# A change to a kernel

A Trainium2 kernel in Tile for eight cores. Each change is traced through the code before it is run; then its result is given, and at the end why.

## The inputs

From the reference program:

~~~python
D_MODEL = 2048
BATCH = 1
SEQ = 256
DEPTH = 1
CHUNK = 64
EPS = 1e-6
MIX_WIDTH = D_MODEL
RET_HEAD_DIM = 128
RET_WIDTH = MIX_WIDTH // 2
RET_HEADS = RET_WIDTH // RET_HEAD_DIM
ROPE_BASE = 10000.0
SWA_HEAD_DIM = 64
SWA_WIDTH = MIX_WIDTH - RET_WIDTH
SWA_HEADS = SWA_WIDTH // SWA_HEAD_DIM
SWA_GQA_RATIO = 8
SWA_KV_HEADS = SWA_HEADS // SWA_GQA_RATIO
SWA_WINDOW = 128
WINDOW_CHUNKS = SWA_WINDOW // CHUNK
RET_COLS = 4 * RET_WIDTH
SWA_Q_COLS = SWA_HEADS * SWA_HEAD_DIM
SWA_KV_COLS = SWA_KV_HEADS * SWA_HEAD_DIM
SWA_COLS = SWA_Q_COLS + 2 * SWA_KV_COLS
IN_COLS = RET_COLS + SWA_COLS
D_FF = ((8 * D_MODEL // 3 + 255) // 256) * 256
CONV_WIDTH = 3
NEG_INF = -1e30
kernel_name = "hybrid_retention_swa_sink_convglu"
_drawn_inputs = setup_float32
def setup_float32(seed: int = 0) -> dict:
    key = jax.random.key(0)
    ks = jax.random.split(key, 13)
    f32 = jnp.float32
    nrm = lambda k, shape: jax.random.normal(k, shape, f32)
    return {
        "x": nrm(ks[0], (BATCH, SEQ, D_MODEL)),
        "ln1": 1.0 + 0.02 * nrm(ks[1], (DEPTH, D_MODEL)),
        "w_in": nrm(ks[2], (DEPTH, D_MODEL, IN_COLS)) * D_MODEL ** -0.5,
        "b_swa": 0.02 * nrm(ks[3], (DEPTH, SWA_COLS)),
        "ret_gn": 1.0 + 0.02 * nrm(ks[4], (DEPTH, RET_WIDTH)),
        "sinks": nrm(ks[5], (DEPTH, SWA_HEADS)),
        "w_out": nrm(ks[6], (DEPTH, MIX_WIDTH, D_MODEL)) * MIX_WIDTH ** -0.5,
        "ln2": 1.0 + 0.02 * nrm(ks[7], (DEPTH, D_MODEL)),
        "w_ffn_in": nrm(ks[8], (DEPTH, D_MODEL, 2 * D_FF)) * D_MODEL ** -0.5,
        "conv_w": nrm(ks[9], (DEPTH, CONV_WIDTH, D_FF)) * CONV_WIDTH ** -0.5,
        "conv_b": 0.02 * nrm(ks[10], (DEPTH, D_FF)),
        "w_ffn_out": nrm(ks[11], (DEPTH, D_FF, D_MODEL)) * D_FF ** -0.5,
        "ln_f": 1.0 + 0.02 * nrm(ks[12], (D_MODEL,)),
    }
def setup_float32(seed=0):
    import zlib
    import numpy as np
    out = dict(_drawn_inputs(seed))
    spreads = {}
    factors = {'ln1': 2.961,
     'b_swa': 12.85,
     'ret_gn': 6.66,
     'sinks': 64.0,
     'ln2': 10.507,
     'conv_b': 14.99,
     'ln_f': 8.467}
    for name, (base, spread) in spreads.items():
        noise = np.random.default_rng([zlib.crc32(name.encode()), seed]).standard_normal(out[name].shape)
        drawn = base * np.exp(spread * noise) if base else spread * noise
        out[name] = __import__('jax').numpy.asarray(drawn.astype(out[name].dtype))
    for name, factor in factors.items():
        out[name] = (out[name] * factor).astype(out[name].dtype)
    return out
def setup_inputs():
    return {k: jnp.asarray(v).astype(jnp.bfloat16) for k, v in setup_float32(0).items()}
~~~

## The kernel

This version passes the check below.

~~~python
import contextlib
import ml_dtypes
import numpy as np
import concourse.bass as bass
from concourse import mybir
from concourse.kernels.custom_comms.operand import DstId, remote_transfer
from concourse.libnrt import PhysicalAddress, get_dma_mask_from_physical, logical_to_physical_core_id
ACT = mybir.ActivationFunctionType
ALU = mybir.AluOpType
AXX = mybir.AxisListType.X
BF = mybir.dt.bfloat16
F32 = mybir.dt.float32
R8 = ("core_a", "core_b", "hbm")
C8 = ("hbm", "core_a", "core_b")
EPS = 1e-6
D = 2048
KT = 16
KI = 8
FS = 704
NB = 6
GROUPS = ((0, 128), (128, 64), (192, 64))
def col_block(r):
    return (r % 2) * 4 + r // 2
def input_shard_spec():
    return {
        "x": (None, None, "hbm"),
        "w_in": (None, "hbm", None),
        "ln1": (None, "hbm"),
        "ret_gn": (None, R8),
        "sinks": (None, R8),
        "w_out": (None, None, C8),
        "ln2": (None, C8),
        "conv_w": (None, None, R8),
        "conv_b": (None, R8),
        "w_ffn_out": (None, None, C8),
        "ln_f": (C8,),
    }
def _tables():
    half = 64
    inv = 10000.0 ** (-np.arange(half, dtype=np.float64) / half)
    ang = np.arange(256, dtype=np.float64)[:, None] * inv[None, :]
    cs = np.stack([np.cos(ang), np.sin(ang)], axis=1)
    cs = cs.reshape(2, 128, 2, 64).transpose(1, 0, 2, 3).reshape(128, 256).astype(np.float32)
    lg = np.log1p(-np.exp2(-5.0 - np.arange(8, dtype=np.float64)))
    i = np.arange(128)
    dist = np.abs(i[:, None] - i[None, :])
    ok = (i[:, None] // 64) <= (i[None, :] // 64)
    sc = 128.0 ** -0.5
    diag = np.exp(lg[:, None, None] * dist) * ok * sc
    off = np.exp(lg[:, None, None] * (128 + i[None, None, :] - i[None, :, None])) * sc
    dec = np.concatenate([off, diag], axis=2).astype(np.float32)
    dec = dec.reshape(8 * 128, 256)
    ident = np.eye(128, dtype=np.float32)
    im = np.zeros((2, 772), np.float32)
    im[0, :64] = 1
    im[1, 64:128] = 1
    NEG = -1e30
    m0 = im[:, 128:386].reshape(2, 2, 129)
    m1 = im[:, 386:772].reshape(2, 2, 193)
    m0[0, :, 64:128] = NEG
    m1[0, :, 128:192] = NEG
    m1[1, :, 0:64] = NEG
    return cs, dec, ident, im
def kernel(tc, ins, outs):
    nc = tc.nc
    cs_np, dec_np, id_np, im_np = _tables()
    bf = lambda a: a.astype(ml_dtypes.bfloat16)
    tf_d = nc.inline_tensor(np.concatenate([cs_np, id_np], axis=1), name="tf_tab")
    id_d = nc.inline_tensor(bf(id_np), name="id_tab")
    dec_d = nc.inline_tensor(bf(dec_np), name="dec_tab")
    im_d = nc.inline_tensor(bf(im_np), name="im_tab")
    x = ins["x"]
    w_in = ins["w_in"]
    POOL = mybir.EngineType.Pool
    SYNC = mybir.DependencyInfo(mybir.DependencyClass.Sync, mybir.DependencyReason.DATA)
    with contextlib.ExitStack() as es:
        es.enter_context(tc.manual_schedule(engines={mybir.EngineType.PE, mybir.EngineType.SP, POOL, mybir.EngineType.DVE, mybir.EngineType.Activation}))
        pid_e = nc.tensor.partition_id()
        wp = es.enter_context(tc.sbuf_pool(name="weights", bufs=1))
        cp = es.enter_context(tc.sbuf_pool(name="consts", bufs=1))
        sp = es.enter_context(tc.sbuf_pool(name="acts", bufs=1))
        tp = es.enter_context(tc.sbuf_pool(name="tmp", bufs=2))
        pp = es.enter_context(tc.psum_pool(name="ps", bufs=1))
        def bank(i, shape, dt, name):
            return pp.tile(shape, dt, tag=f"bank{i}", name=name)
        xn = [sp.tile([128, 1024], BF, name=f"xn{h}") for h in range(2)]
        idb_t = cp.tile([128, 128], BF, name="idb")
        idb = idb_t[:]
        vec = cp.tile([8, 128], BF, name="vec")
        nc.sync.dma_start(out=xn[0][:], in_=x[0, 0:128, :])
        nc.scalar.dma_start(out=idb, in_=id_d[:, :])
        nc.sync.dma_start(out=xn[1][:], in_=x[0, 128:256, :])
        nc.scalar.dma_start(out=vec[:], in_=ins["ln1"][0, :].rearrange("(k p) -> k p", p=128))
        pid_sp = nc.sync.partition_id()
        win = wp.tile([128, KI, 6, 256], BF, tag="big", name="win")
        pair = pid_sp // 2
        w_ret = w_in[0, :, 0:4096].rearrange("(k p) (g m c) -> k p g m c", p=128, m=4, c=256)
        w_q = w_in[0, :, 4096:5120].rearrange("(k p) (m c) -> p k m c", p=128, c=256)
        w_kv = w_in[0, :, 5120:5376].rearrange("(k p) c -> p k c", p=128)
        def load_ret(k):
            return win[:, k, 0:4, :], w_ret[k, :, :, bass.ds(pair, 1), :].rearrange("p g m c -> p (g m) c")
        for k0, n in ((0, 2), (2, 2), (4, 4)):
            (nc.sync if k0 else nc.scalar).dma_start(out=win[:, k0 : k0 + n, 5, :], in_=w_kv[:, k0 : k0 + n, :])
            nc.sync.dma_start(out=win[:, k0 : k0 + n, 4, :], in_=w_q[:, k0 : k0 + n, bass.ds(pair, 1), :].rearrange("p k m c -> p (k m) c"))
        for k in range(5):
            dst, src = load_ret(k)
            nc.sync.dma_start(out=dst, in_=src)
        bsr = cp.tile([1, 256], BF, name="bsr")
        im = cp.tile([128, 772], BF, name="im")
        nc.gpsimd.memset(im[:], 0.0)
        snk = cp.tile([2, 2], BF, name="snk")
        gnr = cp.tile([1, 128], BF, name="gnr")
        def small_loads():
            pid = nc.scalar.partition_id()
            nc.scalar.dma_start(out=bsr[:, 0:128], in_=ins["b_swa"][0:1, bass.ds(pid * 128, 128)])
            kvb = ins["b_swa"][0:1, 1024:1280].rearrange("o (a c) -> o a c", a=2)
            nc.scalar.dma_start(out=bsr[:, 128:256].rearrange("p (a c) -> p a c", a=2), in_=kvb[:, :, bass.ds((pid // 4) * 64, 64)])
            nc.scalar.dma_start(out=im[0:2, :], in_=im_d[:, :])
            nc.scalar.dma_start(out=snk[:], in_=ins["sinks"][0, :].partition_broadcast(2))
            nc.scalar.dma_start(out=gnr[:], in_=ins["ret_gn"][0:1, :])
        queue = []
        def later(dst, src):
            queue.append((dst, src))
        gate = []
        def issue(n):
            for dst, src in queue[:n]:
                d = nc.sync.dma_start(out=dst, in_=src)
                for g in gate:
                    tc.add_manual_dep(d.ins, g.ins.name, SYNC, reason="load after an exchange")
                gate.clear()
            del queue[:n]
        for k in range(5, KI):
            later(*load_ret(k))
        tf = cp.tile([128, 384], F32, name="tf")
        later(tf[:], tf_d[:, :])
        cs = tf[:, 0:256].rearrange("p (h a c) -> p h a c", h=2, a=2)
        idf = tf[:, 256:384]
        dec_t = cp.tile([128, 256], BF, name="dec")
        dec = dec_t[:]
        later(dec, dec_d[bass.ds(pid_sp * 128, 128), :])
        masks = [im[:, 128:386].rearrange("p (a b) -> p a b", a=2), im[:, 386:772].rearrange("p (a b) -> p a b", a=2)]
        wo = wp.tile([128, KT, 256], BF, name="wo")
        wout = [(wo[:, k0 : k0 + 4, :], ins["w_out"][0, 128 * k0 : 128 * k0 + 512, :].rearrange("(k p) c -> p k c", p=128)) for k0 in range(0, 16, 4)]
        for q in (2, 3, 0, 1):
            later(*wout[q])
        n_tables = len(queue) - 2
        cvw = cp.tile([4, FS], BF, name="cvw")
        l2r = cp.tile([2, 128], BF, name="l2r")
        lnf = cp.tile([128, 256], BF, name="lnf")
        small = [
            (cvw[0:3, :], ins["conv_w"][0, :, :]),
            (cvw[3:4, :], ins["conv_b"][0:1, :]),
            (l2r[:], ins["ln2"][0, :].rearrange("(k p) -> k p", p=128)),
            None,
            None,
            (lnf[:], ins["ln_f"][:].partition_broadcast(128)),
        ]
        wf = wp.tile([128, KT, 2, FS], BF, name="wf")
        for c0, c1, n in ((0, 384, 2), (384, 704, 4)):
            for k0 in range(0, 16, n):
                for ab in range(2):
                    src = ins["w_ffn_in"][0, 128 * k0 : 128 * (k0 + n), bass.ds(pid_sp * FS + (5632 * ab + c0), c1 - c0)]
                    later(wf[:, k0 : k0 + n, ab, c0:c1], src.rearrange("(k p) c -> p k c", p=128))
        first = queue[n_tables + 2 :]
        del queue[n_tables + 2 :]
        queue.extend(d or first.pop(0) for d in small)
        queue.extend(first)
        wz = cp.tile([128, 512], BF, name="wz")
        nc.vector.memset(wz[:], 0.0)
        def warm(ps, n):
            for _ in range(n):
                nc.tensor.matmul(ps, lhsT=wz[:, 0:128], rhs=wz[:, 0 : ps.shape[1]], start=True, stop=True)
        warm(bank(5, [128, 512], F32, "warm0")[:], 4)
        vt0 = cp.tile([128, 8], F32, name="vt0")
        def rsqrt_into(out, ms):
            return nc.gpsimd.tensor_tensor(out=out, in0=ms, in1=nhalf[:, 0 : ms.shape[1]], op=ALU.pow)
        ssqr = sp.tile([128, 2], F32, name="ssqr")
        precs = sp.tile([128, 2, 256], BF, name="precs")
        prec = [sp.tile([128, 512], BF, name=f"prec{h}") for h in range(2)]
        mixs = sp.tile([128, 2, 128], BF, name="mixs")
        mixr = [sp.tile([128, 128], BF, name=f"mixr{h}") for h in range(2)]
        mixs_all = sp.tile([128, 8, 2, 128], BF, name="mixs_all")
        mixr_all = [sp.tile([128, 8, 128], BF, name=f"mixr_all{h}") for h in range(2)]
        hall = [sp.tile([128, 8, 2, 128], BF, name=f"hall{h}") for h in range(2)]
        sqall = [sp.tile([128, 8], F32, name=f"sqall{h}") for h in range(2)]
        gall = [[sp.tile([128, 8, 2, 128], BF, name=f"gall{h}{i}") for i in range(3)] for h in range(2)]
        fin = [sp.tile([128, 8, 256], BF, name=f"fin{h}") for h in range(2)]
        finq = [sp.tile([128, 24], F32, name=f"finq{h}") for h in range(2)]
        shared = [ssqr, precs, *prec, mixs_all, *mixr_all, *hall, *sqall, *gall[0], *gall[1], *fin, *finq]
        cc = es.enter_context(tc.collective(replica_groups=[list(range(8))], shared_outs=[t[:] for t in shared], sems=19))
        def core_of(arm, rank):
            node = arm.logical - arm.logical % 8
            pa = PhysicalAddress.from_phys(logical_to_physical_core_id(node + rank, 0, trn_type="TRN2"))
            return pa, get_dma_mask_from_physical(arm.pa.phys, pa.phys)
        def to_partner(*sends):
            for arm in tc.SwitchCoreId([POOL], n=128):
                pa, mask = core_of(arm, arm.logical % 8 ^ 1)
                nq = bin(mask).count("1")
                for dst, src, sem in sends:
                    cc.remote_dma_fused(
                        [remote_transfer(dst_ids=[DstId(rid=pa.rid, pnc=pa.pnc)], dma_engine_mask=mask, remote_sem=cc.sems[sem].sem, src=src, dst=dst)]
                    )
            for dst, src, sem in sends:
                cc.wait_inc(cc.sems[sem], nq, acquire=[dst])
        def allgather(dst, src, sem):
            n = cc.remote_dma_broadcast_einops(dst, src, remote_sem=cc.sems[sem], repeat="R p f -> S p R f")
            cc.wait_inc(cc.sems[sem], n, acquire=[dst])
        ssq = sp.tile([128, 2], F32, name="ssq")
        xT = []
        for h in range(2):
            junk = tp.tile([128, 1024], BF, tag="junk", bufs=1, name=f"junk{h}")
            nc.scalar.activation(junk[:], xn[h][:], ACT.Square, accum_out=ssq[:, h : h + 1])
            t = sp.tile([128, KI, 128], BF, name=f"xT{h}")
            for q in range(0, KI, 4):
                ps = bank((7, 6, 5, 7)[2 * h + q // 4], [128, 4, 128], BF, f"xtp{h}{q}")
                for k in range(q, q + 4):
                    nc.tensor.transpose(ps[:, k - q, :], xn[h][:, 128 * k : 128 * k + 128], idb)
                if h == 0 and q == 0:
                    vps = bank(2, [128, 8], BF, "vps")
                    nc.tensor.transpose(vps[:], vec[:], idb[0:8, 0:8])
                    nc.vector.tensor_copy(vt0[:], vps[:])
                nc.vector.tensor_tensor(out=t[:, q : q + 4], in0=ps[:], in1=vt0[:, q : q + 4].unsqueeze(2).to_broadcast([128, 4, 128]), op=ALU.mult)
            xT.append(t)
        small_loads()
        to_partner((ssqr[:], ssq[:], 12))
        ones_r = cp.tile([1, 128], BF, name="ones_r")
        nc.vector.memset(ones_r[:], 1.0)
        ones_b = cp.tile([128, 1], BF, name="ones_b")
        nc.vector.memset(ones_b[:], 1.0)
        ones_f = cp.tile([128, 128], F32, name="ones_f")
        nc.vector.memset(ones_f[:], 1.0)
        nidb = cp.tile([128, 128], BF, name="nidb")
        nc.vector.tensor_scalar(out=nidb[:], in0=idb, scalar1=-1.0, scalar2=None, op0=ALU.mult)
        nhalf = cp.tile([128, 2], F32, name="nhalf")
        nc.vector.memset(nhalf[:], -0.5)
        rs1, rs1e, rs1h = [], [], []
        def row_scales():
            ss1 = sp.tile([128, 2], F32, name="ss1")
            nc.vector.tensor_tensor(out=ss1[:], in0=ssq[:], in1=ssqr[:], op=ALU.add)
            ms1 = sp.tile([128, 2], F32, name="ms1")
            nc.vector.tensor_scalar(out=ms1[:], in0=ss1[:], scalar1=1.0 / D, scalar2=EPS, op0=ALU.mult, op1=ALU.add)
            rsq1 = sp.tile([128, 2], F32, name="rsq1")
            rsqrt_into(rsq1[:], ms1[:])
            rsq1h = sp.tile([128, 2], F32, name="rsq1h")
            nc.vector.tensor_scalar(out=rsq1h[:], in0=rsq1[:], scalar1=0.5, scalar2=None, op0=ALU.mult)
            rs1[:] = [rsq1[:, h : h + 1] for h in range(2)]
            rsq1e = sp.tile([128, 2], F32, name="rsq1e")
            nc.vector.tensor_scalar(out=rsq1e[:], in0=rsq1[:], scalar1=0.125, scalar2=None, op0=ALU.mult)
            rs1e[:] = [rsq1e[:, h : h + 1] for h in range(2)]
            rs1h[:] = [rsq1h[:, h : h + 1] for h in range(2)]
        csr = []
        def rope_table(h):
            c = sp.tile([128, 2, 64], F32, name=f"csr{h}")
            nc.vector.tensor_scalar(out=c[:], in0=cs[:, h], scalar1=rs1[h], scalar2=None, op0=ALU.mult)
            csr.append(c)
        own = (pid_e % 2) * 128
        oth = 128 - own
        kvc = (pid_e // 4) * 64
        P1, P2, PO = [], [], []
        for h in range(2):
            PO.append(bank(3 * h, [128, 4, 128], F32, f"PO_{h}"))
            P2.append(bank(3 * h + 1, [128, 512], F32, f"P2_{h}"))
            P1.append(bank(3 * h + 2, [128, 4, 128], F32, f"P1_{h}"))
        def project_swa(h, k):
            lt, sk = xT[h][:, k, :], dict(skip_group_check=True)
            nc.tensor.matmul(P2[h][:, 256:384], lhsT=lt, rhs=win[:, k, 4, bass.ds(oth, 128)], start=k == 0, stop=k == KI - 1, **sk)
            kv = win[:, k, 5, :].rearrange("p (a c) -> p a c", a=2)
            nc.tensor.matmul(P2[h][:, 128:256], lhsT=lt, rhs=kv[:, :, bass.ds(kvc, 64)], start=False, stop=False, **sk)
            nc.tensor.matmul(P2[h][:, 0:128], lhsT=lt, rhs=win[:, k, 4, bass.ds(own, 128)], start=False, stop=False, **sk)
        def project(h, k):
            nc.tensor.matmul(PO[h][:], lhsT=xT[h][:, k, :], rhs=win[:, k, 0:4, bass.ds(oth, 128)], start=k == 0, stop=k == KI - 1)
        def project_own(h, k):
            nc.tensor.matmul(P1[h][:], lhsT=xT[h][:, k, :], rhs=win[:, k, 0:4, bass.ds(own, 128)], start=k == 0, stop=False, skip_group_check=True)
        psend = []
        bsw = cp.tile([128, 256], BF, name="bsw")
        def send_swa():
            t = sp.tile([128, 2, 256], BF, name="psends")
            gate.append(nc.scalar.copy(t[:, 0, :], P2[0][:, 128:384]))
            gate.append(nc.vector.tensor_copy(t[:, 1, :], P2[1][:, 128:384]))
            to_partner((precs[:], t[:], 17))
        def send(h):
            t = sp.tile([128, 512], BF, name=f"psend{h}")
            src = PO[h][:].rearrange("p g c -> p (g c)")
            gate.append(nc.vector.tensor_copy(t[:], src) if h else nc.scalar.copy(t[:], src))
            psend.append(t)
            if h:
                to_partner(*((prec[i][:], psend[i][:], 13 + i) for i in range(2)))
        def bias_rows():
            bp = bank(7, [128, 256], F32, "bp")
            nc.tensor.matmul(bp[:], lhsT=ones_r[:], rhs=bsr[:], start=True, stop=True)
            nc.vector.tensor_scalar(out=bsw[:, 0:128], in0=bp[:, 0:128], scalar1=0.125, scalar2=None, op0=ALU.mult)
            nc.vector.tensor_copy(bsw[:, 128:256], bp[:, 128:256])
            for h in range(2):
                nc.vector.tensor_copy(masks[h][0:2, :, 128 + 64 * h], snk[:])
        def accumulate_swa(h):
            sk = dict(skip_group_check=True)
            nc.tensor.matmul(P2[h][:, 0:128], lhsT=idb, rhs=precs[:, h, 128:256], start=False, stop=False, **sk)
            nc.tensor.matmul(P2[h][:, 128:256], lhsT=idb, rhs=precs[:, h, 0:128], start=False, stop=True, **sk)
        def accumulate_ret(h):
            nc.tensor.matmul(P1[h][:].rearrange("p g c -> p (g c)"), lhsT=idb, rhs=prec[h][:, 0:512], start=False, stop=True, skip_group_check=True)
        gnc = cp.tile([128, 1], F32, name="gnc")
        vN, kT_r, kT_s, sw = [], [], [], []
        p_sb = [sp.tile([128, 2, 130 + 128 * h], BF, name=f"p_sb{h}") for h in range(2)]
        nc.vector.memset(p_sb[1][:], 0.0)
        qzs = [sp.tile([128, 2, 128], BF, name=f"qz{h}") for h in range(2)]
        for h in range(2):
            nc.vector.memset(qzs[h][:], 0.0)
        gates, tanhs, values = [], [], []
        def retention(h):
            P = P1[h][:].rearrange("p g c -> p (g c)")
            qk = P[:, 0:256].rearrange("p (a b c) -> p (a b) c", a=2, b=2)
            A = tp.tile([128, 2, 2, 64], BF, tag="rA", name=f"rA{h}")
            B = tp.tile([128, 2, 2, 64], BF, tag="rB", name=f"rB{h}")
            f4 = lambda t: t[:].rearrange("p a b c -> p (a b) c")
            v = sp.tile([128, 128], BF, name=f"vN{h}")
            values.append(lambda: nc.scalar.activation(v[:], P[:, 256:384], ACT.Copy, scale=rs1[h]))
            vN.append(v)
            th = tp.tile([128, 128], F32, tag="th", name=f"th{h}")
            tg = tp.tile([128, 128], F32, tag="tg", name=f"tg{h}")
            def tanh_gate():
                nc.scalar.activation(th[:], P[:, 384:512], ACT.Tanh, scale=rs1h[h])
                nc.gpsimd.tensor_scalar(out=tg[:], in0=th[:], scalar1=1.0, scalar2=rs1h[h], op0=ALU.add, op1=ALU.mult)
            tanhs.append(tanh_gate)
            nc.vector.tensor_tensor(out=f4(A), in0=qk, in1=csr[h][:, 0, :].unsqueeze(1).to_broadcast([128, 4, 64]), op=ALU.mult)
            yield "1"
            nc.vector.tensor_tensor(out=f4(B), in0=qk, in1=csr[h][:, 1, :].unsqueeze(1).to_broadcast([128, 4, 64]), op=ALU.mult)
            yield "1b"
            tps = bank((0, 3)[h], [128, 2, 128], F32, f"rtp{h}")
            sk = dict(skip_group_check=True)
            for a in range(2):
                nc.tensor.matmul(tps[:, a, :], lhsT=A[:, a].rearrange("p b c -> p (b c)"), rhs=idb, start=a == 0, stop=False, **sk)
            for a in range(2):
                nc.tensor.matmul(tps[64:128, a, :], lhsT=B[:, a, 0, :], rhs=idb, start=False, stop=a == 1, **sk)
                nc.tensor.matmul(tps[0:64, a, :], lhsT=B[:, a, 1, :], rhs=nidb[:], start=False, stop=a == 1, **sk)
            qkT = sp.tile([128, 2, 128], BF, name=f"qkT{h}")
            nc.scalar.copy(qkT[:], tps[:])
            kT_r.append(qkT)
            yield "3"
            sg = tp.tile([128, 128], F32, tag="sg", name=f"sg{h}")
            gates.append(lambda: nc.vector.tensor_tensor(out=sg[:], in0=P[:, 384:512], in1=tg[:], op=ALU.mult))
            sps = bank((7, 2)[h], [128, 2, 128], F32, f"rs{h}")
            for s in range(h + 1):
                j = s + 1 - h
                nc.tensor.matmul(sps[:, j, :], lhsT=kT_r[s][:, 1, :], rhs=qkT[:, 0, :], start=True, stop=True)
            yield "5"
            pt = tp.tile([128, 2, 128], BF, tag="rpt", name=f"rpt{h}")
            j0 = 1 - h
            nc.vector.tensor_tensor(out=pt[:, j0:, :], in0=sps[:, j0:, :], in1=dec.rearrange("p (a b) -> p a b", a=2)[:, j0:, :], op=ALU.mult)
            yield "6"
            ops = bank((6, 3)[h], [128, 128], F32, f"ro{h}")
            for s in range(h + 1):
                nc.tensor.matmul(ops[:], lhsT=pt[:, s + 1 - h, :], rhs=vN[s][:], start=s == 0, stop=s == h)
            yield "7"
            st = tp.tile([128, 6], F32, tag="bnst", name=f"bnst{h}")
            nc.vector.bn_stats(st[:], ops[:])
            yield "8"
            mv = tp.tile([128, 2], F32, tag="bnmv", name=f"bnmv{h}")
            nc.vector.bn_aggr(mv[:], st[:])
            ve = tp.tile([128, 1], F32, tag="bnve", name=f"bnve{h}")
            nc.gpsimd.tensor_scalar(out=ve[:], in0=mv[:, 1:2], scalar1=EPS, scalar2=None, op0=ALU.add)
            rg = tp.tile([128, 1], F32, tag="bnrg", name=f"bnrg{h}")
            rsqrt_into(rg[:], ve[:])
            yield "8b"
            oc = tp.tile([128, 128], F32, tag="oc", name=f"oc{h}")
            nc.vector.scalar_tensor_tensor(out=oc[:], in0=ops[:], scalar=mv[:, 0:1], in1=sg[:], op0=ALU.subtract, op1=ALU.mult)
            yield "9"
            ro = tp.tile([128, 128], BF, tag="ro", name=f"rout{h}")
            nc.scalar.activation(ro[:], oc[:], ACT.Copy, scale=rg[:])
            yield "10"
            tp2 = bank((7, 2)[h], [128, 128], BF, f"rot2{h}")
            nc.tensor.transpose(tp2[:], ro[:], idb)
            gate.append(nc.vector.tensor_tensor(out=mixr[h][:], in0=tp2[:], in1=gnc[:].to_broadcast([128, 128]), op=ALU.mult))
            yield "11"
        def swa(h):
            P = P2[h]
            s = sp.tile([128, 5, 64], BF, name=f"sw{h}")
            sv = s[:].rearrange("p a b -> p (a b)")
            nc.vector.scalar_tensor_tensor(out=sv[:, 192:320], in0=P[:, 128:256], scalar=rs1[h], in1=bsw[:, 128:256], op0=ALU.mult, op1=ALU.add)
            nc.vector.scalar_tensor_tensor(out=sv[:, 0:128], in0=P[:, 0:128], scalar=rs1e[h], in1=bsw[:, 0:128], op0=ALU.mult, op1=ALU.add)
            nc.vector.tensor_copy(sv[:, 128:192], sv[:, 192:256])
            sw.append(s)
            yield "1"
            tps = bank((6, 7)[h], [128, 2, 128], BF, f"stp{h}")
            nc.tensor.transpose(tps[:, 0, :], sv[:, 0:128], idb)
            tk = tps[:, 1, :]
            nc.tensor.transpose(tk, sv[:, 128:256], idb)
            yield "2"
            kk = sp.tile([128, 128], BF, name=f"skT{h}")
            nc.scalar.copy(kk[:], tk)
            kT_s.append(kk)
            qz = qzs[h]
            nc.scalar.copy(qz[0:64, 0, :], tps[0:64, 0, :])
            nc.scalar.copy(qz[64:128, 1, :], tps[64:128, 0, :])
            yield "3"
            nk = 128 + 64 * h
            sps = bank((1, 4)[h], [128, 2, 256], F32, f"ss{h}")
            for hd in range(2):
                nc.tensor.matmul(sps[:, hd, 0 : nk + 1], lhsT=im[:, 0:128], rhs=masks[h][:, hd, :], start=True, stop=False, skip_group_check=True)
                if h:
                    nc.tensor.matmul(sps[:, hd, 0:64], lhsT=qz[:, hd, :], rhs=kT_s[0][:, 64:128], start=False, stop=False, skip_group_check=True)
                nc.tensor.matmul(sps[:, hd, nk - 128 : nk], lhsT=qz[:, hd, :], rhs=kk[:], start=False, stop=True, skip_group_check=True)
            yield "4"
            nm = tp.tile([128, 2], F32, tag="nm", name=f"nm{h}")
            nc.vector.reduce_max(nm[:], sps[:, :, 0 : nk + 1], axis=AXX, negate=True)
            yield "5"
            den = tp.tile([128, 2], F32, tag="den", name=f"den{h}")
            p = p_sb[h]
            for hd in range(2):
                nc.scalar.activation(p[:, hd, 64 * h : 64 * h + nk + 1], sps[:, hd, 0 : nk + 1], ACT.Exp, bias=nm[:, hd : hd + 1], accum_out=den[:, hd : hd + 1])
            yield "6"
            nb = h + 1
            pps = bank((7, 6)[h], [128, 2, nb, 128], BF, f"ppt{h}")
            pT = tp.tile([128, 2, nb, 128], BF, tag="pT", name=f"pT{h}")
            for hd in range(2):
                for b in range(nb):
                    nc.tensor.transpose(pps[:, hd, b, :], p[:, hd, 128 * b : 128 * b + 128], idb)
            yield "7"
            rd = tp.tile([128, 2], F32, tag="rd", name=f"rd{h}")
            nc.vector.reciprocal(rd[:], den[:])
            nc.vector.tensor_copy(pT[:], pps[:])
            yield "8"
            ops = bank((1, 4)[h], [128, 2, 64], F32, f"so{h}")
            for hd in range(2):
                for b in range(nb):
                    nc.tensor.matmul(ops[:, hd, :], lhsT=pT[:, hd, b, :], rhs=sw[b + h + 1 - nb][:, 4, :], start=b == 0, stop=b == nb - 1)
            yield "9"
            so = tp.tile([128, 2, 64], BF, tag="so", name=f"sout{h}")
            nc.vector.tensor_tensor(out=so[:], in0=ops[:], in1=rd[:].unsqueeze(2).to_broadcast([128, 2, 64]), op=ALU.mult)
            yield "10"
            tp2 = bank((7, 6)[h], [128, 128], BF, f"sot{h}")
            nc.tensor.transpose(tp2[:], so[:].rearrange("p a b -> p (a b)"), idb)
            gate.append(nc.scalar.copy(mixs[:, h, :], tp2[:]))
            yield "11"
        def mix_exchange(h):
            if h:
                nc.scalar.activation(gel[:], wz[:, 0:1], ACT.Gelu)
            allgather(mixr_all[h][:], mixr[h][:], h)
        gel = cp.tile([128, 1], F32, name="gel")
        xcol = (pid_e // 2) * 256
        x1l = [sp.tile([128, 2, 128], BF, name=f"x1l{h}") for h in range(2)]
        x1b = [sp.tile([128, 2, 128], BF, name=f"x1b{h}") for h in range(2)]
        x1n = [sp.tile([128, 256], BF, name=f"x1n{h}") for h in range(2)]
        op = []
        for h in range(2):
            op.append(None)
        def out_proj_swa(h, cb):
            if not cb:
                op[h] = [bank(b, [128, 128], F32, f"op{h}{b}") for b in ((0, 4), (1, 5))[h]]
            ps = op[h][cb]
            nc.tensor.matmul(ps[:], lhsT=xn[h][:, bass.ds(xcol + 128 * cb, 128)], rhs=idb, start=True, stop=False)
            for r in range(8):
                nc.tensor.matmul(ps[:], lhsT=wo[:, 8 + r, 128 * cb : 128 * cb + 128], rhs=mixs_all[:, r, h, :], start=False, stop=False)
        def out_proj_part(h, q):
            cb = q // 4
            for r in range(2 * (q % 4), 2 * (q % 4) + 2):
                nc.tensor.matmul(op[h][cb][:], lhsT=wo[:, r, 128 * cb : 128 * cb + 128], rhs=mixr_all[h][:, r, :], start=False, stop=r == 7)
        def out_proj(h):
            if h:
                for q in range(8):
                    out_proj_part(1, q)
                x1_stats(0, sq0)
            ps = op[h]
            for cb in range(2):
                last = nc.vector.tensor_tensor(out=x1l[h][:, cb, :], in0=ps[cb][:], in1=vt[:, cb : cb + 1].to_broadcast([128, 128]), op=ALU.mult)
            gate.append(last)
            allgather(hall[h][:].rearrange("p r a b -> p r (a b)"), x1l[h][:].rearrange("p a b -> p (a b)"), 2 + h)
            sq = tp.tile([128, 2, 128], BF, tag="x1sq", name=f"x1sq{h}")
            for cb in range(2):
                nc.scalar.activation(sq[:, cb, :], ps[cb][:], ACT.Square)
            for cb in range(2):
                nc.vector.tensor_copy(x1b[h][:, cb, :], ps[cb][:])
            return sq
        def x1_stats(h, sq):
            qs = bank((6, 0)[h], [128, 1], F32, f"qs{h}")
            for cb in range(2):
                nc.tensor.matmul(qs[:], lhsT=sq[:, cb, :], rhs=ones_b[:], start=cb == 0, stop=cb == 1)
            qf = tp.tile([128, 1], F32, tag="qf", name=f"qf{h}")
            gate.append(nc.vector.tensor_copy(qf[:], qs[:]))
            n = cc.remote_dma_broadcast_einops(sqall[h][:].unsqueeze(2), qf[:], remote_sem=cc.sems[4 + h], repeat="R p f -> S p R f")
            cc.wait_inc(cc.sems[4 + h], n, acquire=[sqall[h][:]])
        def x1_natural(h):
            xt = bank((6, 0)[h], [128, 2, 128], BF, f"x1t{h}")
            for cb in range(2):
                nc.tensor.transpose(xt[:, cb, :], x1b[h][:, cb, :], idb)
            nc.vector.tensor_copy(x1n[h][:], xt[:].rearrange("p a b -> p (a b)"))
        vt = cp.tile([128, 26], F32, name="vt")
        nc.vector.memset(vt[:], 0.0)
        def gain_column():
            gp = bank(6, [128, 1], BF, "gp")
            nc.tensor.transpose(gp[:], gnr[:], idb[0:1, 0:1])
            nc.scalar.copy(gnc[:], gp[:])
        def channel_columns():
            vp2 = bank(7, [128, 26], BF, "vp2")
            nc.tensor.transpose(vp2[:, 0:2], l2r[:], idb[0:2, 0:2])
            for b in range(NB):
                w = 128 if b < 5 else 64
                nc.tensor.transpose(vp2[0:w, 2 + 4 * b : 6 + 4 * b], cvw[:, 128 * b : 128 * b + w], idb[0:4, 0:4])
            nc.scalar.copy(vt[:, 0:22], vp2[:, 0:22])
            nc.scalar.copy(vt[0:64, 22:26], vp2[0:64, 22:26])
        chains = dict(r=retention(0), s=swa(0), R=retention(1), S=swa(1))
        order = (
            "W1 c0 c1 W1 c2 c3 W1 d0 d1 d2 d3 W1 c4 c5 c6 c7 d4 d5 d6 d7 sendS a0 b0 a1 b1 z a2 b2 k n a3 b3 a4 b4 +s *s s1 S1 p0 p1 a5 b5 s2 s3 a6 b6 S2 S3 p2 a7 send0 b7 send1 p3 p4 s4 s5 s6 p5 p6 S4 S5 S6 "
            "p7 q0 s7 s8 ++ r1 r1b x u q1 s9 s10 q2 S7 S8 q3 r3 s11 q4 S9 S10 q5 r5 r6 S11 q6 m r7 q7 ** r8 R1 g r8b X U w4x6 R1b r9 r10 w4x4 R3 r11 0 w6x4 R5 R6 G y0 y1 R7 R8 R8b v y2 y3 w6x4 R9 R10 w6x4 R11 1 "
            "A B C D E F I H o"
        )
        warms = {}
        for step in order.split():
            k = int(step[-1]) if step[-1].isdigit() else -1
            if step[0] == "w":
                i, n = map(int, step[1:].split("x"))
                if i not in warms:
                    warms[i] = bank(i, [128, 128], F32, f"warm{i}")
                warm(warms[i][:], n)
            elif step[0] == "W":
                warm(P1[1][:].rearrange("p g c -> p (g c)"), k)
            elif step == "send0":
                send(0)
            elif step == "send1":
                send(1)
                issue(2 + 4 + 3)
                rope_table(0)
                rope_table(1)
            elif step == "sendS":
                send_swa()
                issue(n_tables)
            elif step == "k":
                bias_rows()
            elif step == "z":
                row_scales()
            elif step == "m":
                allgather(mixs_all[:].rearrange("p r a b -> p r (a b)"), mixs[:].rearrange("p a b -> p (a b)"), 18)
                issue(3)
            elif step[0] == "y":
                out_proj_swa(k // 2, k % 2)
            elif step[0] in "cd":
                project_swa("cd".index(step[0]), k)
            elif step[0] in "ab":
                project("ab".index(step[0]), k)
            elif step[0] in "pq":
                project_own("pq".index(step[0]), k)
            elif step[0] in "+*":
                (accumulate_swa if step[1] == "s" else accumulate_ret)("+*".index(step[0]))
            elif step in "01":
                mix_exchange(int(step))
                issue(3 - 3 * int(step))
            elif step in "xX":
                values["xX".index(step)]()
            elif step in "uU":
                tanhs["uU".index(step)]()
            elif step in "gG":
                gates["gG".index(step)]()
            elif step == "n":
                gain_column()
            elif step == "v":
                channel_columns()
            elif step == "o":
                sq0 = out_proj(0)
                issue(10)
            elif step in "ABCDEFIH":
                out_proj_part(0, "ABCDEFIH".index(step))
            else:
                assert next(chains[step[0]]) == step[1:], step
        wu = wp.tile([128, 8, 5, 256], BF, tag="big", name="wu")
        wuh = wp.tile([128, 4, 256], BF, name="wuh")
        for b in range(5):
            src = ins["w_ffn_out"][0, :, :].rearrange("(r f) c -> f r c", f=FS)
            later(wu[:, :, b, :], src[128 * b : 128 * b + 128])
        for q in range(2):
            src = ins["w_ffn_out"][0, :, :].rearrange("(m q f) c -> q f m c", q=2, f=FS)
            later(wuh[64 * q : 64 * q + 64], src[q, 640:704])
        sq1 = out_proj(1)
        for h in range(2):
            nc.vector.memset(fin[h][:], 0.0)
            nc.vector.memset(finq[h][:], 0.0)
        wl = wp.tile([128, KT, 2, 64], BF, name="wl")
        rs2b, dgs = [], []
        def norm2(h):
            ss = tp.tile([128, 1], F32, tag="ss2", name=f"ss2{h}")
            nc.vector.reduce_sum(ss[:], sqall[h][:], axis=AXX)
            ms = tp.tile([128, 1], F32, tag="ms2", name=f"ms2{h}")
            nc.vector.tensor_scalar(out=ms[:], in0=ss[:], scalar1=1.0 / D, scalar2=EPS, op0=ALU.mult, op1=ALU.add)
            r = tp.tile([128, 1], F32, tag="r2", name=f"r2{h}")
            rsqrt_into(r[:], ms[:])
            dg = tp.tile([128, 128], F32, tag="dg", name=f"dg{h}")
            nc.vector.tensor_scalar(out=dg[:], in0=idf, scalar1=r[:], scalar2=None, op0=ALU.mult)
            dgs.append(dg)
        def norm2_rows(h):
            ps = bank((6, 0)[h], [128, 128], F32, f"rsb{h}")
            nc.tensor.matmul(ps[:], lhsT=ones_f[:], rhs=dgs[h][:], start=True, stop=True)
            b = sp.tile([128, 128], F32, name=f"rs2b{h}")
            nc.vector.tensor_copy(b[:], ps[:])
            rs2b.append(b)
        gT = [sp.tile([128, NB, 128], BF, name=f"gT{h}") for h in range(2)]
        aS = [sp.tile([128, NB, 130], BF, name=f"aS{h}") for h in range(2)]
        nc.vector.memset(aS[0][:, :, 0:2], 0.0)
        for h in range(2):
            nc.vector.memset(gT[h][64:128, 5, :], 0.0)
        slots = sorted((2 * col_block(r) + j, r, j) for r in range(8) for j in range(2))
        unit = [0]
        def ffn_in(h, b):
            w = 128 if b < 5 else 64
            ps = bank(2 + unit[0] % 4, [128, 2, 128], F32, f"u{h}{b}")
            unit[0] += 1
            if b < 5:
                for ab in range(2):
                    for i, (k, r, j) in enumerate(slots):
                        nc.tensor.matmul(ps[:, ab, :], lhsT=wf[:, k, ab, 128 * b : 128 * b + 128], rhs=hall[h][:, r, j, :], start=i == 0, stop=i == KT - 1)
                pa, pbb = ps[:, 0, :], ps[:, 1, :]
            else:
                for i, (k, r, j) in enumerate(slots):
                    nc.tensor.matmul(ps[:, 0, :], lhsT=wl[:, k].rearrange("p a c -> p (a c)"), rhs=hall[h][:, r, j, :], start=i == 0, stop=i == KT - 1)
                pa, pbb = ps[0:64, 0, :], ps[64:128, 0, :]
            return ps, pa, pbb
        def ffn_in_first(n):
            tiles = [bank(2 + b, [128, 2, 128], F32, f"u0{b}") for b in range(n)]
            unit[0] += n
            for i, (k, r, j) in enumerate(slots):
                if i == KT // 2:
                    x1_stats(1, sq1)
                    issue(len(queue))
                for b in range(n):
                    for ab in range(2):
                        nc.tensor.matmul(
                            tiles[b][:, ab, :], lhsT=wf[:, k, ab, 128 * b : 128 * b + 128], rhs=hall[0][:, r, j, :],
                            start=i == 0 and ab == 0, stop=i == KT - 1, skip_group_check=True,
                        )
            return [(0, b, t, t[:, 0, :], t[:, 1, :]) for b, t in enumerate(tiles)]
        def ffn_gate(h, b, ps, pa, pbb):
            w = 128 if b < 5 else 64
            a = aS[h]
            bs = tp.tile([128, 128], BF, tag="bs", bufs=4, name=f"bs{h}{b}")
            y = tp.tile([128, 128], F32, tag="cy", bufs=3, name=f"cy{h}{b}")
            y1 = tp.tile([128, 128], F32, tag="cy1", bufs=3, name=f"cy1{h}{b}")
            y2 = tp.tile([128, 128], F32, tag="cy2", bufs=3, name=f"cy2{h}{b}")
            ge = tp.tile([128, 128], BF, tag="ge", bufs=4, name=f"ge{h}{b}")
            cw = lambda j: vt[0:w, 2 + 4 * b + j : 3 + 4 * b + j]
            nc.vector.tensor_tensor(out=a[0:w, b, 2:130], in0=pa, in1=rs2b[h][0:w, :], op=ALU.mult)
            if h:
                nc.scalar.copy(a[0:w, b, 0:2], aS[0][0:w, b, 128:130])
            nc.scalar.activation(y[0:w, :], a[0:w, b, 0:128], ACT.Identity, scale=cw(0), bias=cw(3))
            nc.vector.tensor_tensor(out=bs[0:w, :], in0=pbb, in1=rs2b[h][0:w, :] if b < 5 else rs2b[h][64:128, :], op=ALU.mult)
            def taps():
                nc.vector.scalar_tensor_tensor(out=y1[0:w, :], in0=a[0:w, b, 1:129], scalar=cw(1), in1=y[0:w, :], op0=ALU.mult, op1=ALU.add)
                nc.vector.scalar_tensor_tensor(out=y2[0:w, :], in0=a[0:w, b, 2:130], scalar=cw(2), in1=y1[0:w, :], op0=ALU.mult, op1=ALU.add)
                nc.scalar.activation(ge[0:w, :], y2[0:w, :], ACT.Gelu)
            def product():
                nc.vector.tensor_tensor(out=gT[h][0:w, b, :], in0=ge[0:w, :], in1=bs[0:w, :], op=ALU.mult)
                if b % 2:
                    i = b // 2
                    allgather(gall[h][i][:].rearrange("p r a b -> p r (a b)"), gT[h][:, b - 1 : b + 1, :].rearrange("p a b -> p (a b)"), [6, 7, 8][i] + 3 * h)
            advance()
            pending.append([taps, product])
        pending = []
        def advance():
            for stages in pending[::-1]:
                stages.pop(0)()
            pending[:] = [p for p in pending if p]
        gh = [sp.tile([128, 4, 128], BF, name=f"gh{h}") for h in range(2)]
        def ffn_out(h):
            g5 = gall[h][2][0:64, :, 1, :].rearrange("p (m q) t -> p m q t", q=2)
            nc.vector.tensor_copy(gh[h][0:64], g5[:, :, 0, :])
            nc.vector.tensor_copy(gh[h][64:128], g5[:, :, 1, :])
            ps = [bank(((7, 6, 2), (1, 0, 3))[h][c], [128, w], F32, f"y{h}{c}") for c, (_, w) in enumerate(GROUPS)]
            cs_ = [slice(c0, c0 + w) for c0, w in GROUPS]
            for c in range(3):
                nc.tensor.matmul(ps[c][:], lhsT=idb, rhs=x1n[h][:, cs_[c]], start=True, stop=False)
            for b in range(4):
                for r in range(8):
                    for c in range(3):
                        nc.tensor.matmul(ps[c][:], lhsT=gall[h][b // 2][:, r, b % 2, :], rhs=wu[:, r, b, cs_[c]], start=False, stop=False)
            for c in range(3):
                for r in range(8):
                    nc.tensor.matmul(ps[c][:], lhsT=gall[h][2][:, r, 0, :], rhs=wu[:, r, 4, cs_[c]], start=False, stop=False)
                for m in range(4):
                    nc.tensor.matmul(ps[c][:], lhsT=gh[h][:, m, :], rhs=wuh[:, m, cs_[c]], start=False, stop=m == 3)
            return ps
        def fin_incs():
            total = 0
            for r in range(8):
                src_pa, dst_pa = (PhysicalAddress.from_phys(logical_to_physical_core_id(q, 0, trn_type="TRN2")) for q in (r, 0))
                total += bin(get_dma_mask_from_physical(src_pa.phys, dst_pa.phys)).count("1")
            return 2 * total
        def ffn_send(h, ps):
            z = sp.tile([128, 256], BF, name=f"z{h}")
            zs = sp.tile([128, 3], F32, name=f"zs{h}")
            jk = tp.tile([128, 256], BF, tag="jk", name=f"jk{h}")
            for c, (c0, w) in enumerate(GROUPS):
                cols = slice(c0, c0 + w)
                last = nc.vector.tensor_tensor(out=z[:, cols], in0=ps[c][:], in1=lnf[:, cols], op=ALU.mult)
                nc.scalar.activation(jk[:, cols], ps[c][:], ACT.Square, accum_out=zs[:, c : c + 1])
            for arm in tc.SwitchCoreId([POOL], n=128):
                me = arm.logical % 8
                pa, mask = core_of(arm, 0)
                sem = cc.sems[15 + h].sem
                for src, dst in ((z[:], fin[h][:, col_block(me), :]), (zs[:], finq[h][:, 3 * me : 3 * me + 3])):
                    cc.remote_dma_fused([remote_transfer(dst_ids=[DstId(rid=pa.rid, pnc=pa.pnc)], dma_engine_mask=mask, remote_sem=sem, src=src, dst=dst)])
                if not me:
                    cc.wait_inc(cc.sems[15 + h], fin_incs(), acquire=[fin[h][:], finq[h][:]])
            return last
        def final(h):
            zj = tp.tile([128, 24], F32, tag="zj", name=f"zj{h}")
            zm = tp.tile([128, 1], F32, tag="zm", name=f"zm{h}")
            nc.vector.tensor_tensor_reduce(out=zj[:], in0=finq[h][:], in1=ones_f[:, 0:24], scale=1.0 / D, scalar=EPS, op0=ALU.mult, op1=ALU.add, accum_out=zm[:])
            zr = tp.tile([128, 1], F32, tag="zr", name=f"zr{h}")
            rsqrt_into(zr[:], zm[:])
            yo = sp.tile([128, D], BF, name=f"yo{h}")
            f = fin[h][:].rearrange("p r c -> p (r c)")
            nc.scalar.activation(yo[:, 1536:2048], f[:, 1536:2048], ACT.Copy, scale=zr[:])
            nc.vector.tensor_scalar(out=yo[:, 0:512], in0=f[:, 0:512], scalar1=zr[:], scalar2=None, op0=ALU.mult)
            nc.vector.tensor_scalar(out=yo[:, 512:1536], in0=f[:, 512:1536], scalar1=zr[:], scalar2=None, op0=ALU.mult)
            return yo
        def store(h, yo):
            rows = outs[0][0, 128 * h : 128 * h + 128, :]
            a = [eng.dma_start(out=rows[:, c0:c1], in_=yo[:, c0:c1]) for eng, c0, c1 in ((nc.sync, 0, 512), (nc.scalar, 1536, 2048), (nc.sync, 512, 1536))]
            return a
        done = ffn_in_first(3)
        norm2(0)
        norm2(1)
        norm2_rows(0)
        for i, (h, b) in enumerate([(1, 0), (1, 1), (1, 2), (0, 3), (0, 4), (0, 5), (1, 3), (1, 4), (1, 5)]):
            if i == 3:
                nc.gpsimd.tensor_copy(wl[:], wf[:, :, :, 640:704])
            done.append((h, b, *ffn_in(h, b)))
            if i == 2:
                x1_natural(0)
                x1_natural(1)
            n = 3 if i == 0 else 1
            for _ in range(n):
                ffn_gate(*done.pop(0))
            if i == 0:
                norm2_rows(1)
        while done:
            ffn_gate(*done.pop(0))
        while pending:
            advance()
        y0 = ffn_out(0)
        y1 = ffn_out(1)
        ffn_send(0, y0)
        yo0 = final(0)
        last = ffn_send(1, y1)
        d0 = store(0, yo0)
        for d in d0:
            tc.add_manual_dep(d.ins, last.ins.name, SYNC, reason="after the last exchange is ready")
        store(1, final(1))
~~~

## The check

Each version is built for the chip and then run in the instruction-level simulator with its race detector on. The run must end, and the outputs must be finite and agree with the reference within bounds. A version can fail by a data race, a semaphore race, a deadlock, NaN or inf, wrong values, a read of memory that it has not written, or a refusal by the build. The simulator fills memory that was never written with NaN and refuses most reads of bytes that still belong to an earlier tile. Tile gives a tile its slot at its first write; tiles of one tag take their slots in the order in which the code first writes them, while other ready work may be reordered; a deadlock over slots is found when the kernel is built. The race detector takes semaphore waits and drains, with what follows from them, as order. Queue order serves between TensorE's matmuls and transposes, except in the row-tile case below; on another engine it does not order a compute instruction's write after an earlier compute instruction's read, whatever the distance. It also counts as data races, when nothing orders them, two engines on one PSUM bank and 32-partition quadrant, reads included; two matmuls from different row tiles of one tiling mode into one bank and quadrant; and two Pool instructions in which different Q7 cores both read or both write the same 16 partitions, the cores being counted from each operand's start partition. A wait on an engine's compute instruction covers its earlier compute instructions. Most reads of SBUF or PSUM bytes last written under another tensor's name are refused, padding included.

## Change 1, to the kernel above

~~~diff
--- before.py
+++ after.py
@@ -102,7 +102,7 @@
         for k0, n in ((0, 2), (2, 2), (4, 4)):
             (nc.sync if k0 else nc.scalar).dma_start(out=win[:, k0 : k0 + n, 5, :], in_=w_kv[:, k0 : k0 + n, :])
             nc.sync.dma_start(out=win[:, k0 : k0 + n, 4, :], in_=w_q[:, k0 : k0 + n, bass.ds(pair, 1), :].rearrange("p k m c -> p (k m) c"))
-        for k in range(5):
+        for k in range(6):
             dst, src = load_ret(k)
             nc.sync.dma_start(out=dst, in_=src)
         bsr = cp.tile([1, 256], BF, name="bsr")
@@ -129,7 +129,7 @@
                     tc.add_manual_dep(d.ins, g.ins.name, SYNC, reason="load after an exchange")
                 gate.clear()
             del queue[:n]
-        for k in range(5, KI):
+        for k in range(6, KI):
             later(*load_ret(k))
         tf = cp.tile([128, 384], F32, name="tf")
         later(tf[:], tf_d[:, :])
@@ -499,8 +499,8 @@
             nc.scalar.copy(vt[0:64, 22:26], vp2[0:64, 22:26])
         chains = dict(r=retention(0), s=swa(0), R=retention(1), S=swa(1))
         order = (
-            "W1 c0 c1 W1 c2 c3 W1 d0 d1 d2 d3 W1 c4 c5 c6 c7 d4 d5 d6 d7 sendS a0 b0 a1 b1 z a2 b2 k n a3 b3 a4 b4 +s *s s1 S1 p0 p1 a5 b5 s2 s3 a6 b6 S2 S3 p2 a7 send0 b7 send1 p3 p4 s4 s5 s6 p5 p6 S4 S5 S6 "
-            "p7 q0 s7 s8 ++ r1 r1b x u q1 s9 s10 q2 S7 S8 q3 r3 s11 q4 S9 S10 q5 r5 r6 S11 q6 m r7 q7 ** r8 R1 g r8b X U w4x6 R1b r9 r10 w4x4 R3 r11 0 w6x4 R5 R6 G y0 y1 R7 R8 R8b v y2 y3 w6x4 R9 R10 w6x4 R11 1 "
+            "c0 c1 c2 c3 d0 d1 d2 d3 c4 c5 c6 c7 d4 d5 d6 d7 sendS a0 b0 a1 b1 z a2 b2 k n a3 b3 a4 b4 p0 +s *s s1 S1 a5 b5 p1 a6 b6 s2 s3 S2 S3 p2 a7 send0 b7 send1 p3 p4 s4 s5 s6 p5 p6 S4 S5 S6 "
+            "p7 q0 s7 s8 ++ r1 r1b x u q1 s9 s10 q2 q3 r3 s11 q4 q5 r5 r6 q6 r7 q7 ** r8 R1 g r8b S7 S8 X U S9 R1b S10 r9 r10 R3 S11 m r11 0 w6x4 R5 R6 G w6x4 R7 R8 R8b v y0 y1 y2 y3 R9 R10 w6x4 R11 1 "
             "A B C D E F I H o"
         )
         warms = {}
~~~

### Trace

1. The diff, hunk by hunk.
- `range(6)`: a sixth `load_ret` goes out on the SP queue at once, into `win[:, 5, 0:4, :]`.
- `range(6, KI)`: the deferred queue loses one load, so `n_tables` changes.
- `order`, line 1: the four `W1` steps (bank 5) are removed; `p0`, `p1`, `s2 s3` move among `+s`, `a5`..`b6`.
- `order`, line 2: `S7 S8`, `S9 S10` and `S11` move from before `r5`/`r7` to after `r8b`. `m` moves after `S11`. The `w4x6`, `w4x4` and one `w6x4` steps are dropped, and `y0 y1` move. Banks 4, 6 and 7 change hands in another order.

2. Loads. Is any k of `win` lost or doubled? Immediate k are 0..5, deferred 6 and 7, so all eight are loaded once. The queue before `small` is 2 + tf + dec + 4 wout = 8, so `n_tables = len(queue) - 2` = 6: k6, k7, tf, dec, wout 2 and 3. Two wout pieces remain, and `issue(2 + 4 + 3)` again starts with them. The count follows the length, so this closes.

3. Removed `W1`. They wrote `P1[1]` with `start=True`. Does something depend on that write? `project_own(1, 0)` has `start=k == 0`, so `q0` itself begins the group and writes all 512 columns. Bank 5's earlier tiles are `warm0` and `xtp14`; the latter is read by the `xT` multiplication before the order begins. Closed by `start=k == 0`.

4. `p0` before `+s`. Bank 2 held `vps`, read by `nc.vector.tensor_copy(vt0[:], vps[:])` long before. `P1_0` is separate from banks 1 and 4. `p0, p1, p2, p3..p7` stay ascending, and `++` follows `p7`. Closed.

5. `s2` after `b6`. `stp0` takes bank 6 after `gp`, whose reader `nc.scalar.copy(gnc[:], gp[:])` is in `n`. `stp1` (S2, bank 7) follows `bp` from `k`. `s7` takes bank 7 for `ppt0` after S3 has read `stp1`. `s11` takes it for `sot0` after s8; `r5` for `rs0` after s11. Each holder's last reader precedes the next holder's first write.

6. Bank 6 on line 2. The users in the new order are:
- s2: `stp0`, last read in s3.
- r7: `ro0`, from `bank((6, 3)[h], ...)` with h = 0.
- S7: `ppt1`, from `bank((7, 6)[h], ...)` with h = 1.
- S11: `sot1`; then `warm6`.

In the old order S7..S11 all stood before r7, so `ppt1` and `sot1` were finished before `ro0` began. Now `ro0` comes first.

7. Is `ro0` finished when S7 writes? Its readers are `nc.vector.bn_stats(st[:], ops[:])`, run by r8, and `scalar_tensor_tensor(out=oc[:], in0=ops[:], ...)`, run between `yield "8b"` and `yield "9"`, that is by step r9. The new text is `r7 q7 ** r8 R1 g r8b S7 S8 X U S9 R1b S10 r9`. S7 thus precedes r9 while `ro0` still has a reader to come.

8. The wait chain. The pool has `bufs=1`, so bank 6 has one slot, and `ppt1` gets it only when every accessor of `ro0` is done.
- TensorE: S7's `nc.tensor.transpose(pps[:, hd, b, :], ...)` waits for r9's `oc` instruction.
- VectorE: S8's `nc.vector.tensor_copy(pT[:], pps[:])` waits for S7, and stands before r9's `oc` on the same queue.
- r9's `oc` therefore waits for S8.

This closes a cycle: r9 → S8 → S7 → r9.

9. Could the scheduler lift `oc` above S8, its inputs `mv` and `sg` being ready? `tc.manual_schedule(engines={...})` names PE, SP, Pool, DVE and Activation, which by its name pins every engine to the written order. The Trainium skill states that VectorE is a strict FIFO (its PSUM page), so the hardware will not let `oc` overtake either. The cycle does not depend on timing.

10. Remaining places. S9 (`so1`, bank 4) follows `ss1`, read by S6. R3 (bank 3) follows `PO_1`, read by send1. R5 (`rs1`, bank 2) follows g, the last reader of `P1_0`. `y2` (banks 1 and 5) follows s10 and G. `m` sends `mixs` after both s11 and S11 have filled it, and still before `y0`. `v` (bank 7) follows r11. These all close.

11. Weighing. Loads, projections and exchanges hold. The single fault is bank 6: `ppt1` is requested between r8b and r9 while `ro0` is live, with S8 ahead of r9 on VectorE. The slot cycle exists on every run in written order and should be found while the kernel is built, before any value is computed. The forecast is a deadlock; the remaining doubt is whether pinned engines may still be reordered.

Verdict before the run: it deadlocks (chance of passing: 4 in 100).

### Result

The version deadlocked.

~~~text
concourse.bass_interp.DeadlockException: Deadlock detected!
Tile ppt1_1008 (needed by I-1010, InstMatmult from kernel.py::416) is waiting for a slot of tag 'bank6' of pool 'ps' (bufs=1); all of that tag's slots are held by ro0_989.
If the tiles on a line above must be live at the same time, raise bufs= for their tag or give some of them another tag.
Core 0, ins I-1011, InstMatmult from kernel.py::416 deadlocked waiting for instruction I-1010, InstMatmult from kernel.py::416 to start in instruction I-1011
Core 0, ins I-1012, InstMatmult from kernel.py::416 deadlocked waiting for instruction I-1011, InstMatmult from kernel.py::416 to start in instruction I-1012
Core 0, ins I-1016, InstTensorCopy from kernel.py::420 deadlocked waiting for instruction I-1011, InstMatmult from kernel.py::416 to complete in instruction I-1016
Core 0, ins I-1016, InstTensorCopy from kernel.py::420 deadlocked waiting for instruction I-1013, InstMatmult from kernel.py::416 to complete in instruction I-1016
Core 0, ins I-1016, InstTensorCopy from kernel.py::420 deadlocked waiting for instruction I-1012, InstMatmult 
~~~

## Trying a fix

Step 8 found this fault: `ppt1_1008` is S7's tile, `ro0_989` the bank6 holder, and I-1016 S8's `tensor_copy`. The repair must place every reader of `ro0` before S7. Moving only `r9` does so and keeps the later S7 to S11; the message is cut.

~~~diff
--- before.py
+++ after.py
@@ -501,5 +501,5 @@
         order = (
             "c0 c1 c2 c3 d0 d1 d2 d3 c4 c5 c6 c7 d4 d5 d6 d7 sendS a0 b0 a1 b1 z a2 b2 k n a3 b3 a4 b4 p0 +s *s s1 S1 a5 b5 p1 a6 b6 s2 s3 S2 S3 p2 a7 send0 b7 send1 p3 p4 s4 s5 s6 p5 p6 S4 S5 S6 "
-            "p7 q0 s7 s8 ++ r1 r1b x u q1 s9 s10 q2 q3 r3 s11 q4 q5 r5 r6 q6 r7 q7 ** r8 R1 g r8b S7 S8 X U S9 R1b S10 r9 r10 R3 S11 m r11 0 w6x4 R5 R6 G w6x4 R7 R8 R8b v y0 y1 y2 y3 R9 R10 w6x4 R11 1 "
+            "p7 q0 s7 s8 ++ r1 r1b x u q1 s9 s10 q2 q3 r3 s11 q4 q5 r5 r6 q6 r7 q7 ** r8 R1 g r8b r9 S7 S8 X U S9 R1b S10 r10 R3 S11 m r11 0 w6x4 R5 R6 G w6x4 R7 R8 R8b v y0 y1 y2 y3 R9 R10 w6x4 R11 1 "
             "A B C D E F I H o"
         )
~~~

At `r9`, `mv` comes from `r8b` and `sg` from `g`, so `oc` waits for nothing later. `ro0` then has no reader after S7, and bank 6 passes from `ro0` to `ppt1`, `sot1` and `warm6`, each finished before the next holder. The chain order r8b, r9, r10 holds, and `oc` has two slots. The other banks close in the written order; the remaining risk is a race or exchange fault that the build deadlock hid. Chance of passing: 92 in 100.

The patched version passed the check.

The run confirms that the written order now closes for the build and that no race or wrong value lay hidden behind the deadlock; the patched version was not run on a chip. The patch cures the fault. It gives up only the place of `r9` after `S10`: `oc` now stands ahead of `S8` on VectorE. Everything else in the change stands. The try is too strict in "must place every reader of `ro0` before S7": by the code, `r9` between `S7` and `S8` would also break the cycle, since the transposes of `S7` run on TensorE and `oc` needs nothing that stands behind them; that order was not run.

## Why change 1 failed

The rule is that a tag with one slot serves one live tile: `bufs=1` is in the code, the wait for the slot in the message. The passing kernel has the same bank choices, but all of S7 to S11 stood before r7, so `ppt1` was finished before `ro0` began. The link through `oc` comes from the code and is not among the printed lines.

On a chip. The build stops while the instructions are being ordered, so no program exists and nothing reaches a chip.

The trace in hindsight. The forecast was right, and for the right cause. Steps 7 and 8 decided it.

Step 1 is false in "one `w6x4` steps are dropped": both orders hold three. It is also false that bank "7" changes hands in another order: `bp`, `stp1`, `ppt0`, `sot0`, `rs0`, `rot20`, `vp2` stand in both.

Step 3 is false in "`warm0` and `xtp14`": bank 5 held `xtp10`, while `xtp14` took bank 7.

Step 6 lists s2 among the users "on line 2"; it is on line 1.

Step 9 guessed from the name of `manual_schedule` that the written order is pinned. The result bears this out: `oc` was not lifted above S8, which settles the doubt in step 11. The patched version, which moves only `r9` ahead of S7 in that order, passed.

To carry over. When steps of a hand-written order move across each other, list for each single-slot bank the last accessors of the old tile and the new tile's first write. Where such an accessor stands after that write, check that neither the write nor anything depending on the new tile stands ahead of it, or ahead of anything it waits for, on the same engine.
